# A change to a kernel

A Trainium2 kernel in Tile. Each change is traced through the code before it is run; then its result is given, and at the end why.

## The inputs

From the reference program:

~~~python
D_MODEL = 1024
BATCH = 1
SEQ = 512
DEPTH = 2
N_MIXERS = 3
POOL_WINDOWS = (2, 4, 8, 16)
POOL_GROUPS = len(POOL_WINDOWS)
POOL_GROUP_DIM = D_MODEL // POOL_GROUPS
SGU_CHUNK = 128
SGU_WIDTH = D_MODEL
SGU_HEAD_DIM = 128
SGU_HEADS = SGU_WIDTH // SGU_HEAD_DIM
MLA_HEADS = 16
MLA_Q_LORA = 256
MLA_KV_LORA = 128
MLA_NOPE = 128
MLA_ROPE = 64
MLA_V = 128
ROPE_THETA = 10000.0
Q_BLOCK = 128
D_FF = 4 * D_MODEL
RMS_EPS = 1e-6
LN_EPS = 1e-5
MAX_POS_OFFSET = 4096
N_POOL_LAYERS = len(range(0, DEPTH, N_MIXERS))
N_SGU_LAYERS = len(range(1, DEPTH, N_MIXERS))
N_MLA_LAYERS = len(range(2, DEPTH, N_MIXERS))
kernel_name = 'hybrid_pool_sgu_mla_decoder'
~~~

The reference program's inputs, by name, type and shape:

~~~text
x: float32 [1, 512, 1024]
c: float32 [1, 1024]
positions: int32 [1, 512]
ada_w: float32 [2, 1024, 6144]
ada_b: float32 [2, 6144]
norm_mix_g: float32 [2, 1024]
norm_mlp_g: float32 [2, 1024]
pool_w: float32 [1, 4, 256, 256]
pool_scale: float32 [1, 1024]
sgu_w_in: float32 [1, 1024, 2048]
sgu_ln_g: float32 [1, 1024]
sgu_ln_b: float32 [1, 1024]
sgu_w_s: float32 [1, 8, 128, 128]
sgu_b_s: float32 [1, 8, 128]
sgu_w_out: float32 [1, 1024, 1024]
mla_w_dq_dkv: float32 [0, 1024, 448]
mla_q_norm_g: float32 [0, 256]
mla_kv_norm_g: float32 [0, 128]
mla_w_uq: float32 [0, 256, 3072]
mla_w_ukv: float32 [0, 128, 4096]
mla_w_o: float32 [0, 2048, 1024]
mlp_w1: float32 [2, 1024, 4096]
mlp_w2: float32 [2, 4096, 1024]
final_g: float32 [1024]
~~~

## The kernel

This version passes the check below. Parts that the changes do not touch are left out, as marked.

~~~python
from contextlib import ExitStack
import concourse.bass as bass
import concourse.tile as tile
from concourse import mybir
from concourse._compat import with_exitstack
F32 = mybir.dt.float32
F32R = mybir.dt.float32r
AF = mybir.ActivationFunctionType
ALU = mybir.AluOpType
PSUM = bass.MemoryType.PSUM
PE = mybir.EngineType.PE
P = 128
D = 1024
S = 512
KD = D // P
NT = S // P
HEADS = 8
# ... lines 18 to 24 stand in the diff
V_C, V_ADAB, V_MIX, V_MLP, V_N = 0, 8, 104, 120, 136
def c_sc(n, k):
    return 24 * n + 2 * k
def c_sh(n, k):
    return 24 * n + 2 * k + 1
# ... lines 30 to 63 stand in the diff
        if words % LINE:
            pool.tile([P, words % LINE], F32, name="shift", tag=f"shift{len(shifts)}", bufs=1)
            shifts.append(words)
    shifts = []
    def f32(t):
        return t.bitcast(F32)
    def bank(name, pool=None):
# ... lines 71 to 77 stand in the diff
    G.memset(mhalf, -0.5)
    ident = cp.tile([P, P], F32, name="ident")
    G.memset(ident, 0.0)
    G.affine_select(out=ident, in_=ident, compare_op=ALU.not_equal, fill=1.0, base=0, pattern=[[-1, P]], channel_multiplier=1)
    mods = [cp.tile([P, 48], F32, name=f"mods{i}") for i in range(2)]
    scl = [[cp.tile([P, KD], F32, name=f"scl{i}{n}") for n in range(2)] for i in range(2)]
    GAP = 16
    shift(big, BASE - GAP)
# ... lines 86 to 92 left out
    cb = big.tile([P, D], F32, name="cb")
    gb_ = [big.tile([P, D], F32, name="gb", tag="gb")]
    def X(t):
        return x_[t // 2][:, t % 2]
    def H(k, c):
        return h_[0][:, 0, k, c], h_[0][:, 1, k, c]
    shift(sm, 64)
    def mod(i, c):
# ... lines 101 to 113 stand in the diff
        for q in range(n):
            c = slice(D // n * q, D // n * (q + 1))
            A.activation(h[:, c], r[:, c], AF.Copy)
# ... lines 117 to 132 left out
    def mm3(o, w, m, first, last, two=None, half=None, **kw):
# ... lines 134 to 139 left out
        T.matmul(o, wh, ml, start=False, stop=False, **kw)
        for c in (slice(0, two), slice(two, None)) if two else (ALL,):
            T.matmul(o[:, c], wh, mh[:, c], start=False, stop=last and c.stop is None, **kw)
    def finish_mods(i, b, pm):
        V.tensor_tensor(mods[i][:, 2 * b : 2 * b + 2], pm, vec[:, V_ADAB + 48 * i + 2 * b : V_ADAB + 48 * i + 2 * b + 2], ALU.add)
        n, q = divmod(b, 12)
        if q < 8:
            g0 = (V_MIX, V_MLP)[n] + 8 * i + q
            V.scalar_tensor_tensor(scl[i][n][:, q : q + 1], mod(i, 2 * b), 1.0, vec[:, g0 : g0 + 1], ALU.add, ALU.mult)
# ... lines 149 to 155 stand in the diff
        if j == 0:
            pmv[i, b] = sm.tile([P, 2], F32, name="pmv", tag="pmv")
        if late:
            A.activation(pmv[i, b][:, j : j + 1], f32(latest[0])[:, 0:1], AF.Copy)
        V.scalar_tensor_tensor(r, r, 1.0, cb, ALU.mult, ALU.mult, accum_out=pmv[i, b][:, j : j + 1])
        if j == 1:
            finish_mods(i, b, pmv.pop((i, b)))
    def get_gb():
        return big.tile([P, D], F32, name="ada", tag="gb")
    def late_gb():
        r = get_gb()
        A.activation(r[:, 0:1], f32(latest[0])[:, 0:1], AF.Copy)
        return r
# ... lines 169 to 175 stand in the diff
    def spread_cols(cols, name):
        po = bank("pb")[0:KD, 0:P]
        T.transpose(po, cols, ident)
        r = sm.tile([KD, P], F32, name="line", tag="line", bufs=1)
        A.activation(r, po, AF.Copy)
        line = dram.tile([KD, P], F32, name=name)
        G.dma_start(line, r)
        gb_[0] = big.tile([P, D], F32, name="gb", tag="gb")
        G.dma_start(gb_[0], line.rearrange("(o k) p -> o (k p)", o=1).to_broadcast([P, D]))
    def power(v, n):
        r = sm.tile([P, n], F32, name="rr", tag=f"rr{n}")
        G.tensor_tensor(r, v, mhalf[:, 0:n], ALU.pow)
        return r
    def rsqrt(src, mul, eps, n):
# ... lines 190 to 196 stand in the diff
        return ytile(name).rearrange("p t d -> p (t d)").rearrange("p (k s) -> p k s", k=KD)
    xf = featurewise("xf")
    with (
        tc.tile_pool(name="st", bufs=1) as st,
        tc.tile_pool(name="st2", bufs=2) as st2,
        tc.manual_schedule(engines={mybir.EngineType.DVE, mybir.EngineType.Activation, mybir.EngineType.SP}),
# ... lines 203 to 209 stand in the diff
            G.memset(band[:, :, g], 1.0 / (2 << g))
        m = band.rearrange("p n g w -> p (n g) w")
        G.affine_select(out=m, in_=m, compare_op=ALU.is_ge, fill=0.0, base=0, pattern=[[0, 8], [1, W]], channel_multiplier=-1)
        for g in range(4):
            m = band[:, :, g]
            G.affine_select(out=m, in_=m, compare_op=ALU.is_ge, fill=0.0, base=(2 << g) - 1, pattern=[[0, 2], [-1, W]], channel_multiplier=1)
        edge = st.tile([P, 16], F32, name="edge")
# ... lines 217 to 233 left out
        ca = st.tile([P, KD], F32, name="ca")
        A.activation(ca, vec[:, V_C : V_C + KD], AF.Silu)
        cab = st.tile([P, KD, P], F32, name="cab")
# ... lines 237 to 249 left out
        bandr = st.tile([P, NT, 4, W], F32, name="bandr")
        rt = []
        def rms():
# ... lines 253 to 259 left out
        tiles, taken, nslot = {}, {tag: [] for tag in ("w4", "wh", "wl")}, [0]
        queue = LOADS.split()
        pw = st.tile([P, KD, 256], F32, name="pw")
        def places(name):
            kind = name.rstrip("0123456789")
            if kind == "n" and int(name[1]) > 1:
                return slots[0:1]
            return [slots[(nslot[0] + j) % len(slots)] for j in range({"ag": 2, "m": 1, "gt": 1, "n": 1}.get(kind, 0))]
        def load(name):
            kind, d = name.rstrip("0123456789"), [int(c) for c in name if c.isdigit()]
# ... lines 270 to 285 stand in the diff
            def free(pool, tag):
                bufs = 3 if pool is w4 else 5
                return len(taken[tag]) < bufs or taken[tag][-bufs]
            while queue and all(free(*at) for at in places(queue[0])):
                load(queue.pop(0))
        def take(name, j=0):
            r, tag, n = tiles.pop((name, j))
            taken[tag][n] = True
            return r
        def column(name, out):
            r = take(name)
            V.scalar_tensor_tensor(r, r, 1.0, cb, ALU.mult, ALU.mult, accum_out=out)
        b0 = st.tile([P, KD], F32, name="b0")
# ... lines 299 to 305 stand in the diff
            V.tensor_tensor(mods[0][:, c], pm4[g], vec[:, V_ADAB + c.start : V_ADAB + c.stop], ALU.add)
            V.scalar_tensor_tensor(scl[0][0][:, k], mods[0][:, c.start : c.stop : 2], 1.0, vec[:, V_MIX + k.start : V_MIX + k.stop], ALU.add, ALU.mult)
            sh = mods[0][:, c.start + 1 : c.stop : 2]
            V.scalar_tensor_tensor(b0[:, k], sh, win * (1.0 / win), sh, ALU.mult, ALU.subtract)
        pgs, dgs = {}, {}
        def gm(g):
            po = pgs[g] = bank("pg", xz)[:, 0:256]
# ... lines 313 to 355 left out
        def add(g, h):
            c = slice(256 * g, 256 * g + 256)
            V.tensor_tensor(x_[h][:, :, c], x_[h][:, :, c], pos.pop((g, h)), ALU.add)
        def sums_of(g, t, on=A):
# ... lines 360 to 373 left out
        def n_(k, j):
            if k not in pm2:
                pm2[k] = sm.tile([P, 2], F32, name="pm2", tag="pmv")
            column(f"n{k}{j}", pm2[k][:, j : j + 1])
        def n_fin(k):
            for q in range(2):
                c, b = c_sc(1, k) + q, V_ADAB + c_sc(1, k) + q
                A.activation(mod(0, c), pm2[k][:, q : q + 1], AF.Identity, bias=vec[:, b : b + 1])
            g = vec[:, V_MLP + k : V_MLP + k + 1]
# ... lines 383 to 389 stand in the diff
            A.activation(wk[k][1], wk[k][0], AF.Copy)
        def sweep_lo(k):
            V.tensor_tensor(wk[k][2], wk[k][0], f32(wk[k][1]), ALU.subtract)
        s3 = sm.tile([P, NT], F32, name="s3", tag="s3", bufs=1)
        diag = st.tile([P, NT, P], F32, name="diag")
        ht, rbs = {}, []
        def sum3():
            V.tensor_reduce(s3, ssg[:, :, 0:3], mybir.AxisListType.X, ALU.add)
            V.tensor_scalar(s3, s3, RMS_EPS, None, ALU.add)
        def tot():
            V.tensor_tensor(s3, s3, ssg[:, :, 3], ALU.add)
            rt.append(power(s3, NT))
        def spread_norms():
# ... lines 403 to 415 left out
        def norm_lo(k):
            h, l = H(k, ALL)
            V.scalar_tensor_tensor(l, ht[k], mod(0, c_sh(1, k)), f32(h), ALU.add, ALU.subtract)
        def norm_32(k):
            A.activation(xf[:, k], ht.pop(k), AF.Identity, bias=mod(0, c_sh(1, k)))
        work = dict(
            rowc=lambda: spread_row(cb, 0, AF.Silu),
            rowp=lambda: spread_row(psb, 2, AF.Copy),
            cab=lambda: V.tensor_copy(cab, ca.unsqueeze(2).to_broadcast([P, KD, P])),
# ... lines 425 to 431 stand in the diff
            on_v, op = op.endswith("V"), op.rstrip("V")
            kind, d = op.rstrip("0123456789"), [int(c) for c in op if c.isdigit()]
            work[kind](*d, *([V] if on_v else []))
            loads()
        sweep = [bank("po", xz) for _ in range(SWEEP - 4)] + [bank("po") for _ in range(4)]
        busy("sweep", sweep[0])
        for k in range(KD):
# ... lines 439 to 454 left out
            fs = [slice(P * f, P * f + P) for f in range(SWEEP)]
            for f in range(EARLY):
                o = sweep[f].rearrange("p (s h) -> p s h", h=2)
                T.matmul(o, wl[:, fs[f]], xh, start=(k == 0), stop=False)
                T.matmul(o, wh[:, fs[f]], xh, start=False, stop=False)
            for f in range(EARLY):
                o = sweep[f].rearrange("p (s h) -> p s h", h=2)
                T.matmul(o, wh[:, fs[f]], xl, start=False, stop=(k == KD - 1))
# ... lines 463 to 470 stand in the diff
    CHAIN = {5: (0, 1), 6: (1, 1), 4: (1, 0)}
# ... lines 472 to 488 stand in the diff
            def y(t, dh):
                if not y_:
                    y_.append(ytile("y"))
                return y_[0][:, t, S * dh : S * dh + S]
            def square(t):
                A.activation(t, t, AF.Square)
# ... lines 495 to 518 left out
            def a_parts(step):
# ... lines 520 to 524 left out
                if step == 0:
                    first, half = slice(0, 256), slice(256, 512)
# ... lines 527 to 540 left out
            def a_sums(step):
# ... lines 542 to 548 left out
                first, half = slice(0, 256), slice(256, 512)
# ... lines 550 to 572 left out
            def s_prep(u):
# ... lines 574 to 576 left out
                def add(o, r, n):
                    G.dma_start(o, w1b[quad_at(c, j), r, n], accum_op=ALU.add)
                t = b(0, 0)
                if m in (5, 6):
                    V.tensor_tensor(t, t, b(*CHAIN[m]), ALU.add)
                if m == 5:
                    add(b(0, 1), 1, 1)
                wb = b(1, 1) if m == 3 else b(1, 0) if m == 2 else b(0, 1) if m == 7 else t
                w = split(wb)
# ... lines 586 to 595 stand in the diff
                return w
            XS, ZS = [], []
            def s_run(u, w):
# ... lines 599 to 623 left out
                A.activation(t, po if m == 4 else t, AF.Relu)
                square(t)
            held = {}
# ... lines 627 to 633 stand in the diff
            def p_prep(u):
                c, m = u
                B = held
                def s_tile(name):
                    return su.tile([P, 4, 2, P], F32, name=name, tag=name)
                if m == 1:
                    wb = B["t"] = b_of(c, 0, 0, True)
                    a = quad(c, 0, 0)
                elif m == 5:
                    wb = B["t"]
                    a = B["s"] = s_tile("s")
                    V.tensor_tensor(a, quad(c, 1, 0), quad(c, 1, 1), ALU.subtract)
                elif m == 6:
                    wb = B["t"]
# ... lines 648 to 653 left out
                elif m == 3:
                    wb = b_of(c, 1, 1)
                    a = B.pop("s")
                    V.tensor_tensor(a, quad(c, 0, 1), a, ALU.add)
                elif m == 7:
                    wb = B.pop("b12")
                    a = B.pop("u")
                elif m == 2:
                    wb = b_of(c, 1, 0)
                    a = quad(c, 0, 1)
                else:
                    wb = B.pop("t")
# ... lines 666 to 670 left out
                nxt = {1: 5, 5: 6, 6: 4}.get(m)
# ... lines 672 to 724 left out
            kept = {}
            def q_run(u, o):
                dh, t = u
                end = (i, dh, t) == (1, 1, NT - 1)
# ... lines 729 to 731 left out
                for c in range(0, S, n):
                    po = bank("pm", xz)
                    for k in range(KD):
                        w = cut(pairs(wq[dh][k // 2], k % 2), ALL, slice(c // 2, (c + n) // 2))
                        two = S // 2 if narrow[0] and k == KD - 1 and n == S else None
                        mm3(po[:, 0:n], cut(o, ALL, k), w, k == 0, k == KD - 1, two)
                    last(t, S * dh + c, n, po[:, 0:n], None if end else y(t, dh))
                if dh and t == 2:
                    ending()
            done = first(put)
# ... lines 742 to 749 stand in the diff
                    units.append(("p", (c, m)))
                    units += fs[0:n]
                    fs = fs[n:]
            units += [("q", (dh, t)) for dh in range(2) for t in range(NT)]
            prep = {"f": f_prep, "s": s_prep, "p": p_prep, "q": q_prep}
            run = {"f": f_run, "s": s_run, "p": p_run, "q": q_run}
            def items(kind, u):
# ... lines 757 to 763 stand in the diff
                    m += 1
                return m
            ready = {}
            extra, at = list(extra), 0
            for n, (kind, u) in enumerate(units):
                for m in range(n, ahead(n)):
                    if m not in ready:
                        ready[m] = prep[units[m][0]](units[m][1])
                while at < len(extra) and extra[at][0] <= n:
                    extra[at][1]()
                    at += 1
                if i == 0:
                    for step in range(5):
# ... lines 777 to 787 stand in the diff
        xt = X(t)[:, c0 : c0 + n]
        if y is not None:
            V.tensor_tensor(y, y, src, ALU.add)
        V.tensor_tensor(tmp, src if y is None else y, gb_[0][:, c0 : c0 + n], ALU.mult)
        V.tensor_tensor(xt, xt, tmp, ALU.add)
        if t not in sums:
            sums[t] = sm.tile([P, 4], F32, name="sums", tag=f"sums{t}", bufs=1), []
        s, cs = sums[t]
        A.activation(tmp, xt, AF.Square, scale=D**-0.5, accum_out=s[:, len(cs) : len(cs) + 1])
# ... lines 797 to 801 left out
    def rms(t):
# ... lines 803 to 836 left out
    def modulation(q, get):
        return lambda: ada_tile(*column_at(q), ada_load(ada1[q], get))
    def modulation_late(q, n, get, wait=4):
        r = []
        return [(n, lambda: r.append(ada_load(ada1[q], get))), (n + wait, lambda: ada_tile(*column_at(q), r[0], True))]
    def ending0():
        h_[0] = hparts(0)
# ... lines 844 to 851 stand in the diff
        w = [split(raw4(src[q].rearrange("p a b -> p (a b)"))) for q in range(4)]
        return lambda k: pairs(w[k // 2], k % 2)
    with (
        tc.tile_pool(name="lp", bufs=1) as lp,
        tc.tile_pool(name="up", bufs=8) as up,
        tc.tile_pool(name="gp", bufs=8) as gp,
        tc.tile_pool(name="ur", bufs=2) as ur,
    ):
        v4 = ytile("v")
# ... lines 861 to 869 stand in the diff
        for ch in range(2):
            wv = blocks(w_v[ch])
            for hf in range(2):
                ts = (2 * hf, 2 * hf + 1)
                pos = {t: bank("po", xz) for t in ts}
                for k in range(KD):
                    for t in ts:
                        mm3(pos[t], H(k, tok[t]), wv(k), k == 0, k == KD - 1)
                    if k == LATE and (ch, hf) == (0, 0):
                        normed(1, 1, 0)
                for t in ts:
                    A.activation(vt[t][:, ch], pos[t], AF.Gelu)
        for t in range(NT):
# ... lines 883 to 890 left out
            for n, op in ((0, ALU.mult), (1, ALU.add)):
                V.tensor_tensor(v, v, lnt[:, n].rearrange("p (a b) -> p a b", a=2), op)
        u, gt, wu = {}, {}, {}
        ex = [modulation(q, get4) for q in range(24, 32)]
        ex += [lambda: spread_cols(mods[1][:, c_g(0, 0) : c_g(0, 0) + KD], "gainm")]
        ex += [modulation(q, get4) for q in range(32, 36)]
        def do_u(n):
# ... lines 898 to 904 stand in the diff
            for k in range(KD):
                mm3(po, cut(wv, ALL, k), apart(H(k, ALL)), k == 0, k == KD - 1)
            u[n] = up.tile([P, S], F32, name="u", tag="u")
            A.activation(in_row(u[n]), in_turn(po), AF.Gelu)
            for _ in range(3):
                if ex:
                    ex.pop(0)()
        def do_mix(hd):
            po = bank("po", xz)
            ch, c0 = hd // 4, P * (hd % 4)
# ... lines 915 to 929 left out
        for dh in range(2):
            wo = blocks(w_o[dh])
            early = 6 if dh == 0 else KD
# ... lines 933 to 946 left out
    def first1(put):
# ... lines 948 to 951 left out
        for hf in range(2):
            c = slice(256 * hf, 256 * hf + 256)
            for f in range(n):
                for k in range(KD):
                    mm3(pos[f][:, c], cut(wf[f], ALL, k), apart(H(k, c)), k == 0, k == KD - 1)
                if f == n - 2 and hf == 0:
                    normed(1, 1, 1)
                    spill(1)
        for f in range(n):
            put(f, pos[f].rearrange("p (r c) -> p r c", r=2))
        return n
# ... lines 963 to 969 stand in the diff
        c = slice(c0, c0 + n)
        if t < NT - 1:
            if end:
                r = rms(t)
# ... lines 974 to 989 stand in the diff
def _ada_columns():
    tiles = []
    for n in range(2):
        sh, sc, g = (8 * (3 * n + m) for m in range(3))
        for k in range(KD):
            tiles += [sc + k, sh + k]
        tiles += [g + k for k in range(KD)]
    return tiles
def _lay_out(inp):
    import numpy as np
    def f(name):
        return np.asarray(inp[name], dtype=np.float32)
    def cols(v):
        return v.reshape(-1, P).T
    def fmajor(w, ct):
        return w.reshape(KD, P, -1, ct).transpose(2, 1, 0, 3).reshape(-1, P, KD * ct)
    def halves(w):
        return w.reshape(4, 2, P, 2, S // 2, 2).transpose(3, 0, 2, 5, 1, 4).reshape(2, 4, P, 2, S)
    order = _ada_columns()
    d = {}
    d["xtok"] = f("x")[0].reshape(NT, P, D)
    adab = f("ada_b").reshape(2, 48, P)[:, order]
    d["vecs"] = np.concatenate([cols(v) for v in (f("c"), adab, f("norm_mix_g"), f("norm_mlp_g"))], axis=1)
    d["rows"] = np.stack([f("c")[0], adab[0, 16:24].reshape(-1), f("pool_scale")[0]])
    d["fgrow"] = f("final_g")
# ... lines 1015 to 1029 stand in the diff
    win = f("sgu_w_in")[0]
    d["w_v"] = halves(win[:, D:])
    d["w_u"] = fmajor(win[:, :D], P)
    d["w_o"] = halves(f("sgu_w_out")[0])
    d["wsT"] = f("sgu_w_s")[0].transpose(2, 0, 1)
    d["lnp"] = np.concatenate([f("sgu_ln_g")[0], f("sgu_ln_b")[0]])
    d["bs"] = f("sgu_b_s")[0].reshape(-1)
    return {k: np.ascontiguousarray(v) for k, v in d.items()}
def kernel(**inputs):
# ... lines 1039 to 1042 left out
    for name, a in _lay_out(inputs).items():
        arrays[f"in_{name}"] = a
        args.append(nc.dram_tensor(f"in_{name}", a.shape, mybir.dt.from_np(a.dtype), kind="ExternalInput").ap())
    args.append(nc.dram_tensor("out_0", (4, P, 2, S), F32, kind="ExternalOutput").ap())
# ... lines 1047 to 1051 left out
~~~

## The check

Each version is built for the chip and then run in the instruction-level simulator with its race detector on. The run must end, and the outputs must be finite and agree with the reference within bounds. A version can fail by a data race, a semaphore race, a deadlock, NaN or inf, wrong values, a read of memory that it has not written, or a refusal by the build. The simulator fills memory that was never written with NaN and refuses most reads of bytes that still belong to an earlier tile. Tile gives a tile its slot at its first write; tiles of one tag take their slots in the order in which the code first writes them, while other ready work may be reordered; a deadlock over slots is found when the kernel is built. The race detector takes semaphore waits and drains, with what follows from them, as order. Queue order serves between TensorE's matmuls and transposes, except in the row-tile case below; on another engine it does not order a compute instruction's write after an earlier compute instruction's read, whatever the distance. It also counts as data races, when nothing orders them, two engines on one PSUM bank and 32-partition quadrant, reads included; two matmuls from different row tiles of one tiling mode into one bank and quadrant; and two Pool instructions in which different Q7 cores both read or both write the same 16 partitions, the cores being counted from each operand's start partition. A wait on an engine's compute instruction covers its earlier compute instructions. Most reads of SBUF or PSUM bytes last written under another tensor's name are refused, padding included.

## Change 1, to the kernel above

~~~diff
--- before.py
+++ after.py
@@ -18,7 +18,7 @@
 RMS_EPS = 1e-6
 LN_EPS = 1e-5
 SWEEP = 7
-LATE = 5
+LATE = 6
 LINE = 128
 SHIFT = {"o": 64, "q": 0, "g": 0}
 BASE = 32
@@ -30,34 +30,272 @@
 def c_g(n, k):
     return 24 * n + 16 + k
 LOADS = """
-    x m20 ag2 m22 m21 m23 gt11 pw2 gt10 m12 m10 m13 m11 m33 ag0 m01 pw1 m02 m00 m03 m32 m30 ag3 pw0 m31
-    n11 pw3 raw0 n00 n21 n01 raw1
+    x m20 ag2 m22 m21 m23 gt11 pw2 gt10 m12 m10 m13 m11 m33 ag0 m01 pw1 m02 m00 m03 m32 m30 ag3 pw0 m31 n11 pw3 raw0 n00 n21 n01 raw1
 """
 WORK = """
-    cab edge sq0 rowc sq2 sq3 sq1V rms m20 m22 rowp m21 m23 gt11 fin2 bandr gm2 win2 we2 gt10 pd2 win1 m12
-    pr2 win3 m10 gc1 m11 bc1 ad21 m13 gm0 ad20 sm23 fin1 m33 we1 pd1 win0 m01 sm22 m02 m00 m03 pr1 ad10
-    fin0 pd0 m32 gm3 m30 we0 pr0 m31 fin3 sm10 pd3 ad11 we3 sm21 sm11 hi0 pr3 sm20 ad00 sm13 sm12 sm01
-    ad01 sm02 sm03 n00 tn2 sm00 tn0 ad30 s3 ad31 n01 sm30 sm31 sm33 sm32 td2 tot td0 tn3 nf0 n21 n11 tn1
-    diag td3 td1 lo0
+    cab edge sq0 rowc sq2 sq3 sq1V rms m20 m22 rowp m21 m23 gt11 fin2 bandr gm2 win2 we2 gt10 pd2 win1 m12 pr2 win3 m10 gc1 m11 bc1 ad21 m13 gm0 ad20 sm23 fin1 m33 we1 pd1 win0 m01 sm22 m02 m00 m03 pr1 ad10 fin0 pd0 m32 gm3 m30 we0 pr0 m31 fin3 sm10 pd3 ad11 we3 sm21 sm11 hi0 pr3 sm20 ad00 sm13 sm12 sm01 ad01 sm02 sm03 n00 tn2 sm00 tn0 ad30 s3 ad31 n01 sm30 sm31 sm33 sm32 td2 tot td0 tn3 nf0 n21 n11 tn1 diag td3 td1 sp0 sp1 lo0
 """
 GM = [0, 2, 3]
 GT = [1]
+MP = (0, 3)
 BUSY = {"rowc": 10, "gm2": 7, "win2": 3, "gm3": 2, "rb": 2, "sweep": 4}
 EARLY = 2
-COLUMNS = (0, 5, 8, 11, 14, 17, 20, 23, 26, 29, 32, 35, 38, 41, 44, 47, 50, 53, 56, 64, 64, 64, 64, 64)
-A_PARTS = (0, 0, 1, 3, 4)
+COLUMNS = (0, 5, 8, 11, 13, 16, 19, 22, 25, 28, 30, 33, 36, 39, 42, 45, 47, 50, 53, 61, 61, 61, 61, 61)
+LEAD = dict(SP=0.0, POOL=0.0, ACT=9.0, DVE=9.0, PE=13.0, fresh=7.0)
+A_PARTS = (0, 0, 1, 2, 7)
+class Plan:
+    HOP = 0.08
+    QUEUED = 2.5
+    SPARE = 3.0
+    def __init__(self):
+        self.ops, self.on, self.allocs, self.caps, self.fresh = [], False, {}, {}, set()
+    def engine(self, real, name, pools=None):
+        plan = self
+        class Proxy:
+            def __getattr__(_, attr):
+                f = getattr(real, attr)
+                if not callable(f) or attr[0].isupper():
+                    return f
+                def call(*a, **kw):
+                    if not plan.on:
+                        return f(*a, **kw)
+                    plan.record(name, attr, f, a, kw)
+                return call
+        return Proxy()
+    def pool(self, real, fresh=False):
+        plan = self
+        class Pool:
+            def tile(_, *a, **kw):
+                t = real.tile(*a, **kw)
+                if plan.on:
+                    plan.allocs.setdefault(t.tensor.tag, []).append(t.tensor.name)
+                    plan.caps[t.tensor.tag] = t.tensor.bufs or t.tensor.tag_meta.bufs
+                    if fresh:
+                        plan.fresh.add(t.tensor.tag)
+                return t
+        return Pool()
+    def record(self, name, attr, f, a, kw):
+        aps = [x for x in a if hasattr(x, "tensor")]
+        out = [kw["out"]] if "out" in kw else aps[:1]
+        ins = [x for x in aps if x is not out[0]] + [x for k, x in kw.items() if k not in ("out", "accum_out") and hasattr(x, "tensor")]
+        if "accum_out" in kw:
+            out.append(kw["accum_out"])
+        self.ops.append((name, attr, lambda: f(*a, **kw), out, ins, kw))
+    @staticmethod
+    def words(ap):
+        import numpy as np
+        if ap.space == bass.MemoryType.DRAM:
+            return np.zeros(1, dtype=np.int64)
+        (ps, _), *free = ap.ap
+        n = np.zeros(1, dtype=np.int64) + (int(ap.offset) % ps if ps else int(ap.offset))
+        for step, count in free:
+            if step:
+                n = (n[:, None] + np.arange(count) * step).reshape(-1)
+        return n
+    @staticmethod
+    def cost(name, attr, out, ins, kw):
+        n = max(x.free_size() for x in out + ins)
+        psum = any(x.space == PSUM for x in out + ins)
+        if attr == "dma_start":
+            mb = out[0].free_size() * out[0].partition_size() / 2**18
+            return (5.05 * mb, 3.6 + 4.8 * mb) if kw.get("accum_op") else (2.7 * mb, 0.9 + 5.2 * mb)
+        if name == "PE":
+            n = out[0].free_size()
+            t = max((n + 6) / 2400, 0.1117) if ins[0].dtype == F32R else 2 * max((n + 6) / 2400, 0.1055)
+            return t, t + 0.165
+        if name == "DVE":
+            t = n / 960 + 0.065
+            return t, t + 0.09
+        if name == "ACT":
+            t = n / 1200 + (0.05 if psum else 0.095)
+            return t, t + 0.112
+        return (0.75, 0.8) if n < 4 else (n / 950 + 0.1, n / 950 + 0.12)
+    def graph(self):
+        import numpy as np
+        wrote, reads = {}, {}
+        self.preds, self.tiles = [], []
+        for i, (name, attr, _, out, ins, kw) in enumerate(self.ops):
+            preds, tiles = set(), []
+            for ap, w in [(x, False) for x in ins] + [(x, True) for x in out]:
+                key = ap.tensor.name
+                if getattr(ap.tensor, "tag", None) is None:
+                    continue
+                if key not in tiles:
+                    tiles.append(key)
+                at = self.words(ap)
+                if key not in wrote:
+                    n = 1
+                    for d in ap.tensor.shape:
+                        n *= d
+                    wrote[key], reads[key] = np.full(n, -1), []
+                preds.update(np.unique(wrote[key][at]).tolist())
+                if w:
+                    hit = np.zeros(len(wrote[key]), dtype=bool)
+                    hit[at] = True
+                    kept = []
+                    for j, r in reads[key]:
+                        h = hit[r]
+                        if h.any():
+                            preds.add(j)
+                        if not h.all():
+                            kept.append((j, r[~h]))
+                    reads[key] = kept
+                    wrote[key][at] = i
+                else:
+                    reads[key].append((i, at))
+            preds = {j for j in preds if j >= 0 and j != i and not (name == "PE" and self.ops[j][0] == "PE")}
+            self.preds.append(preds)
+            self.tiles.append(tiles)
+    def run(self, lead):
+        import heapq
+        ops, caps, self.on = self.ops, self.caps, False
+        self.graph()
+        N = len(ops)
+        cost = [self.cost(o[0], o[1], o[3], o[4], o[5]) for o in ops]
+        tag, users = {}, {}
+        for i, o in enumerate(ops):
+            for ap in o[3] + o[4]:
+                if ap.tensor.name in self.tiles[i]:
+                    tag[ap.tensor.name] = ap.tensor.tag
+                    users.setdefault(ap.tensor.name, []).append(i)
+        users = {t: sorted(set(u)) for t, u in users.items()}
+        order = {t: [x for x in a if x in users] for t, a in self.allocs.items()}
+        before = {t: [x for x in users if tag[x] == t and x not in order.get(t, [])] for t in order}
+        succs = [[] for _ in ops]
+        for i, p in enumerate(self.preds):
+            for j in p:
+                succs[j].append(i)
+        for t, a in order.items():
+            a = before[t] + a
+            n = caps[t]
+            for k in range(n, len(a)):
+                first = users[a[k]][0]
+                over = sorted((x for x in a[:k] if users[x][-1] < first), key=lambda x: users[x][-1])
+                spare = max(0, n - 1 - (k - len(over)))
+                for x in over[: len(over) - spare][-n:]:
+                    for j in users[x]:
+                        succs[j].append(first)
+        t, at = lead["PE"], {}
+        for i, o in enumerate(ops):
+            if o[0] == "PE":
+                at[i] = t
+                t += cost[i][0]
+        late = [0.0] * N
+        for i in range(N - 1, -1, -1):
+            x = min([late[j] - cost[j][1] for j in succs[i] if j > i], default=t + 20)
+            if i in at:
+                x = min(x, at[i] + cost[i][1])
+            late[i] = x
+        left = [len(p) for p in self.preds]
+        when = [0.0] * N
+        done = [None] * N
+        start = [None] * N
+        ready = {e: [] for e in ("PE", "DVE", "ACT", "POOL", "SP")}
+        pe = [i for i, o in enumerate(ops) if o[0] == "PE"]
+        ppos = 0
+        opened, nxt, held, togo = set(), {t: 0 for t in order}, {t: len(before[t]) for t in order}, {x: len(u) for x, u in users.items()}
+        place = {x: (t, k) for t, a in order.items() for k, x in enumerate(a)}
+        def fits(i):
+            need = {}
+            for x in self.tiles[i]:
+                if x in place and x not in opened:
+                    t, k = place[x]
+                    if t in self.fresh and now < lead["fresh"] or k != nxt[t] + need.get(t, 0) or held[t] + need.get(t, 0) >= caps[t]:
+                        return False
+                    need[t] = need.get(t, 0) + 1
+            return True
+        events, now, free, queue = [], 0.0, {e: lead[e] for e in ready}, 0.0
+        for x in lead.values():
+            heapq.heappush(events, (x, -1))
+        for i in range(N):
+            if any(ap.space == PSUM and ap.tensor.name not in place for ap in ops[i][3] + ops[i][4]):
+                when[i] = lead["PE"]
+            if not left[i] and ops[i][0] != "PE":
+                heapq.heappush(ready[ops[i][0]], (late[i], i))
+        count = 0
+        while count < N:
+            moved = True
+            while moved:
+                moved = False
+                for e in ready:
+                    if free[e] > now + 1e-9 or e == "SP" and queue > now + self.QUEUED:
+                        continue
+                    if e == "PE":
+                        pick = pe[ppos] if ppos < len(pe) and not left[pe[ppos]] and when[pe[ppos]] <= now + 1e-9 and fits(pe[ppos]) else None
+                    else:
+                        pick, back = None, []
+                        while ready[e]:
+                            k, i = heapq.heappop(ready[e])
+                            if when[i] <= now + 1e-9 and fits(i):
+                                pick = i
+                                break
+                            back.append((k, i))
+                        for x in back:
+                            heapq.heappush(ready[e], x)
+                    if pick is None:
+                        continue
+                    i = pick
+                    if e == "PE":
+                        ppos += 1
+                    for x in self.tiles[i]:
+                        if x in place and x not in opened:
+                            t, _ = place[x]
+                            opened.add(x)
+                            nxt[t] += 1
+                            held[t] += 1
+                    start[i] = now
+                    if ops[i][1] == "dma_start":
+                        issue = 0.85 if e == "POOL" else 0.35
+                        free[e] = now + issue
+                        queue = max(queue, now + issue) + cost[i][0]
+                        end = max(queue + 1.8, now + cost[i][1]) + 0.7
+                        heapq.heappush(events, (queue - self.QUEUED + 0.01, -1))
+                    else:
+                        free[e] = now + cost[i][0]
+                        end = now + cost[i][1]
+                    heapq.heappush(events, (free[e], -1))
+                    heapq.heappush(events, (end, i))
+                    moved = True
+            if not events:
+                stuck = [(e, ops[r[0][1]][1]) for e, r in ready.items() if r]
+                raise RuntimeError(f"nothing to do at {now}: {stuck} {count} of {N}")
+            now, i = heapq.heappop(events)
+            if i < 0:
+                continue
+            done[i] = now
+            count += 1
+            for x in self.tiles[i]:
+                togo[x] -= 1
+                if not togo[x] and tag[x] in held and (x in opened or x in before[tag[x]]):
+                    held[tag[x]] -= 1
+            for j in succs[i]:
+                if i in self.preds[j]:
+                    left[j] -= 1
+                    hop = now + (0.0 if ops[i][0] == ops[j][0] else self.HOP)
+                    if ops[i][1] == "dma_start" and ops[j][1] == "scalar_tensor_tensor" and late[j] > now + 2 * self.SPARE:
+                        hop = now + self.SPARE
+                    when[j] = max(when[j], hop)
+                    if hop > now:
+                        heapq.heappush(events, (hop, -1))
+                    if not left[j] and ops[j][0] != "PE":
+                        heapq.heappush(ready[ops[j][0]], (late[j], j))
+        for i in sorted(range(N), key=lambda i: (start[i], i)):
+            ops[i][2]()
+        self.ops, self.allocs, self.caps, self.fresh = [], {}, {}, set()
 @with_exitstack
 def decoder_kernel(ctx: ExitStack, tc: tile.TileContext, xtok, vecs, rows, fgrow, ada0, adag, ada1, pool_w, w1s, w1, w1f, w1b, w2, w2e, w_v, w_u, w_o, wsT, lnp, bs, out):
     nc = tc.nc
-    V, A, G, T = nc.vector, nc.scalar, nc.gpsimd, nc.tensor
+    plan = Plan()
+    V, A, G, T, Y = (plan.engine(e, n) for e, n in ((nc.vector, "DVE"), (nc.scalar, "ACT"), (nc.gpsimd, "POOL"), (nc.tensor, "PE"), (nc.sync, "SP")))
+    ORDERED = {mybir.EngineType.DVE, mybir.EngineType.Activation, mybir.EngineType.SP, mybir.EngineType.Pool}
     ctx.enter_context(tc.manual_schedule(engines={PE}))
-    big = ctx.enter_context(tc.tile_pool(name="big", bufs=1))
-    w4 = ctx.enter_context(tc.tile_pool(name="w4", bufs=3))
-    wts = ctx.enter_context(tc.tile_pool(name="wts", bufs=5))
-    cp = ctx.enter_context(tc.tile_pool(name="cp", bufs=1))
-    sm = ctx.enter_context(tc.tile_pool(name="sm", bufs=3))
-    ps = ctx.enter_context(tc.tile_pool(name="ps", bufs=4, space=PSUM))
-    xz = ctx.enter_context(tc.tile_pool(name="xz", bufs=4, space=PSUM))
+    big = plan.pool(ctx.enter_context(tc.tile_pool(name="big", bufs=1)))
+    w4 = plan.pool(ctx.enter_context(tc.tile_pool(name="w4", bufs=3)))
+    wts = plan.pool(ctx.enter_context(tc.tile_pool(name="wts", bufs=5)))
+    cp = plan.pool(ctx.enter_context(tc.tile_pool(name="cp", bufs=1)))
+    sm = plan.pool(ctx.enter_context(tc.tile_pool(name="sm", bufs=3)))
+    ps = plan.pool(ctx.enter_context(tc.tile_pool(name="ps", bufs=4, space=PSUM)))
+    xz = plan.pool(ctx.enter_context(tc.tile_pool(name="xz", bufs=4, space=PSUM)))
     ALL = slice(None)
     tok = [slice(P * t, P * t + P) for t in range(NT)]
     def shift(pool, words):
@@ -71,7 +309,7 @@
         pool = pool or ps
         return pool.tile([P, S], F32, name=name, tag="mm" if pool is ps else "xz")
     vec = cp.tile([P, V_N], F32, name="vec")
-    nc.sync.dma_start(vec, vecs)
+    Y.dma_start(vec, vecs)
     ones = cp.tile([P, P], F32, name="ones")
     V.memset(ones, 1.0)
     mhalf = cp.tile([P, 4], F32, name="mhalf")
@@ -101,13 +339,13 @@
         return mods[i][:, c : c + 1]
     def raw4(src):
         r = w4.tile([P, D], F32, name="raw", tag="w4")
-        nc.sync.dma_start(r, src)
+        Y.dma_start(r, src)
         return r
     def wtile(tag, dt=F32R):
         return wts.tile([P, D], dt, name=tag, tag=tag)
+    latest = [None]
     def wpair():
         return wtile("wh"), wtile("wl")
-    latest = [None]
     def split(r, n=1):
         h, l = wpair()
         latest[0] = h
@@ -149,7 +387,7 @@
     pmv = {}
     def ada_load(src, get):
         r = get()
-        nc.sync.dma_start(r, src)
+        Y.dma_start(r, src)
         return r
     def ada_tile(i, t, r, late=False):
         b, j = divmod(t, 2)
@@ -169,7 +407,7 @@
     def get4():
         return w4.tile([P, D], F32, name="ada", tag="w4")
     h32, xd = [], []
-    dram = ctx.enter_context(tc.tile_pool(name="dram", bufs=1, space=bass.MemoryType.DRAM))
+    dram = plan.pool(ctx.enter_context(tc.tile_pool(name="dram", bufs=1, space=bass.MemoryType.DRAM)))
     def spill(h, queue=G):
         xd.append(dram.tile([P, 2, D], F32, name=f"xd{h}{len(h32)}"))
         queue.dma_start(xd[h], x_[h])
@@ -190,7 +428,7 @@
         v = sm.tile([P, n], F32, name="rv", tag=f"rv{n}")
         V.tensor_scalar(v, src, mul, eps, ALU.mult, ALU.add)
         return power(v, n)
-    vy = ctx.enter_context(tc.tile_pool(name="vy", bufs=1))
+    vy = plan.pool(ctx.enter_context(tc.tile_pool(name="vy", bufs=1)))
     def ytile(name):
         return vy.tile([P, NT, D], F32, name=name, tag="y")
     def featurewise(name):
@@ -203,7 +441,7 @@
     ):
         row = st.tile([P, D], F32, name="row")
         for r in range(3):
-            (nc.sync, nc.scalar)[r > 0].dma_start(row[32 * r : 32 * r + 1], rows[r : r + 1])
+            (Y, A)[r > 0].dma_start(row[32 * r : 32 * r + 1], rows[r : r + 1])
         W = P + 16
         band = st.tile([P, 2, 4, W], F32, name="band")
         for g in range(4):
@@ -270,16 +508,16 @@
             for j, (pool, tag) in enumerate(places(name)):
                 r = pool.tile([P, D], F32, name="ada", tag=tag) if pool is w4 else wtile(tag, F32)
                 src = {"ag": lambda g: adag[GM.index(g), j], "m": lambda g, q: ada0[4 * g + q], "gt": lambda g, q: ada0[32 + 2 * GT.index(g) + q], "n": lambda k, q: ada0[16 + 2 * k + q]}[kind]
-                nc.sync.dma_start(r, src(*d))
+                Y.dma_start(r, src(*d))
                 tiles[name, j] = r, tag, len(taken[tag])
                 taken[tag].append(False)
                 nslot[0] += kind != "n" or d[0] <= 1
             if kind == "x":
                 for t in range(NT):
-                    nc.sync.dma_start(X(t), xtok[t])
+                    Y.dma_start(X(t), xtok[t])
             elif kind == "pw":
                 c = slice(2 * d[0], 2 * d[0] + 2)
-                nc.sync.dma_start(pw[:, c], pool_w[:, c])
+                Y.dma_start(pw[:, c], pool_w[:, c])
             elif kind == "raw":
                 sweep_load(d[0])
         def loads():
@@ -299,7 +537,14 @@
         pm4 = [sm.tile([P, 4], F32, name="pm4", tag=f"pm4{g}", bufs=1) for g in range(4)]
         pmg = [sm.tile([P, 2], F32, name="pmg", tag=f"pmg{g}", bufs=1) for g in range(4)]
         def m(g, j):
-            column(f"m{g}{j}", pm4[g][:, j : j + 1])
+            if g not in MP:
+                column(f"m{g}{j}", pm4[g][:, j : j + 1])
+                return
+            if j == 0:
+                pm4[g] = bank("pm4")[:, 0:4]
+            r = take(f"m{g}{j}").rearrange("p (k c) -> p k c", k=KD)
+            for k in range(KD):
+                T.matmul(pm4[g][:, j : j + 1], r[:, k], ca[:, k : k + 1], start=(k == 0), stop=(k == KD - 1))
         def fin(g):
             win = 2 << g
             c, k = slice(4 * g, 4 * g + 4), slice(2 * g, 2 * g + 2)
@@ -383,7 +628,7 @@
             A.activation(scl[0][1][:, k : k + 1], mod(0, c_sc(1, k)), AF.Identity, scale=g, bias=g)
         def sweep_load(k):
             r = st2.tile([P, D], F32, name="raw", tag="raw")
-            nc.sync.dma_start(r[:, 0 : P * SWEEP], w1s[k])
+            Y.dma_start(r[:, 0 : P * SWEEP], w1s[k])
             wk[k] = [r[:, 0 : P * SWEEP]]
         def sweep_hi(k):
             wk[k] += [t[:, LINE - GAP : LINE - GAP + P * SWEEP] for t in wpair()]
@@ -425,7 +670,7 @@
             sq=lambda t, on=A: squares(ss[:, t : t + 1], t, slice(0, D), on),
             sm=sums_of, rms=rms, edge=edges, bandr=bands, m=m, n=n_, nf=n_fin, fin=fin, gm=gm, gt=gt, gc=gc, bc=bc, we=we,
             win=windows, pd=pooled, pr=product, ad=add, tn=turn, td=turned, s=lambda _: sum3(), tot=tot,
-            diag=spread_norms, hi=sweep_hi, lo=sweep_lo,
+            diag=spread_norms, hi=sweep_hi, lo=sweep_lo, sp=lambda h: spill(h, A),
         )
         loads()
         for op in WORK.split():
@@ -463,8 +708,6 @@
             for f in range(EARLY, SWEEP):
                 mm3(sweep[f], ((wh[:, fs[f]], wl[:, fs[f]])), (xh, xl), k == 0, k == KD - 1)
         first_column = [ada_load(ada1[0], get_gb)]
-        for h in range(2):
-            spill(h, nc.scalar)
     ORDER = (1, 5, 6, 3, 7, 2, 4)
     ORDER2 = (1, 2, 5, 6, 3, 7, 4)
     IN_X = (1, 6, 7, 4)
@@ -472,17 +715,20 @@
     def parts(o, a):
         A.activation(o[0], a, AF.Copy)
         V.tensor_tensor(o[1], a, f32(o[0]), ALU.subtract)
-    FROM = (2, 2)
+    FROM = (3, 2)
     def mlp(i, first, extra, last, ending):
         with (
-            tc.tile_pool(name="gq", bufs=3) as gq,
-            tc.tile_pool(name="su", bufs=1) as su,
-            tc.tile_pool(name="pad0", bufs=1) as pad0,
-            tc.tile_pool(name="op", bufs=2) as op,
-            tc.tile_pool(name="pad1", bufs=1) as pad1,
-            tc.tile_pool(name="w2p", bufs=3) as w2p,
-            tc.tile_pool(name="hx", bufs=1) as hx,
+            tc.tile_pool(name="gq", bufs=3) as gq_,
+            tc.tile_pool(name="su", bufs=1) as su_,
+            tc.tile_pool(name="pad0", bufs=1) as pad0_,
+            tc.tile_pool(name="op", bufs=2) as op_,
+            tc.tile_pool(name="pad1", bufs=1) as pad1_,
+            tc.tile_pool(name="w2p", bufs=3) as w2p_,
+            tc.tile_pool(name="hx", bufs=1) as hx_,
+            tc.manual_schedule(engines={PE} if i else ORDERED),
         ):
+            gq, su, pad0, op, pad1, w2p, hx = (plan.pool(p, True) for p in (gq_, su_, pad0_, op_, pad1_, w2p_, hx_))
+            plan.on = i == 0
             shift(pad0, SHIFT["o"])
             shift(pad1, SHIFT["q"] - SHIFT["o"])
             g, y_ = {}, []
@@ -586,10 +832,7 @@
                 if m == 6:
                     add(t, *CHAIN[4])
                 nxt = (c, j + 1) if j == 0 else (c + 1, 0)
-                if (i, c, j) == (0, 1, 0):
-                    more = {1: [(c, j, 1, 0), (c, j, 0, 1)], 2: [(c, j, 1, 1)], 3: [(*nxt, 0, 0)], 7: [(*nxt, 0, 1)], 4: [(*nxt, 1, 1)]}.get(m, [])
-                else:
-                    more = {1: [(c, j, 0, 1)], 5: [(c, j, 1, 1)], 3: [(c, j, 1, 0)], 7: [(*nxt, 0, 0)], 2: [(*nxt, 0, 1)], 4: [(*nxt, 1, 1)]}.get(m, [])
+                more = {1: [(c, j, 0, 1)], 5: [(c, j, 1, 1)], 3: [(c, j, 1, 0)], 7: [(*nxt, 0, 0)], 2: [(*nxt, 0, 1)], 4: [(*nxt, 1, 1)]}.get(m, [])
                 for at in more:
                     if at[0] < 4:
                         blk(*at)
@@ -627,7 +870,7 @@
             def b_of(c, r, n, chain=False):
                 kw = dict(name="bt", tag="bt", bufs=1) if chain else dict(name="b", tag="b", bufs=2)
                 t = w2p.tile([P, 4, S], F32, **kw)
-                nc.sync.dma_start(t, w2[i, c, r, n])
+                Y.dma_start(t, w2[i, c, r, n])
                 return t
             def b_add(t, c, r, n):
                 G.dma_start(t, w2[i, c, r, n], accum_op=ALU.add)
@@ -742,8 +985,13 @@
             units = [("f", (0, f)) for f in range(done, 8)]
             for c in range(3):
                 early = i == 0 and c == 0
-                fs = [("s", (c + 1, j, m)) for j in range(2) for m in (ORDER2 if early and j == 0 else ORDER)]
-                lead, step = (3, (0, 3, 2, 2, 2, 2, 0)) if early else (2, (1, 2, 3, 2, 2, 2, 0))
+                fs = []
+                for j in range(2):
+                    if 2 * c + 2 + j < FROM[i]:
+                        fs += [("f", (c + 1, 4 * j + f)) for f in range(4)]
+                    else:
+                        fs += [("s", (c + 1, j, m)) for m in ORDER]
+                lead, step = (2, (1, 1, 2, 2, 1, 2, 0)) if early else (2, (1, 2, 3, 2, 2, 2, 0))
                 units += fs[0:lead]
                 fs = fs[lead:]
                 for m, n in zip(ORDER2, step):
@@ -757,7 +1005,7 @@
                 return {"f": 1, "s": 1, "p": 2, "q": 4 if u[1] == 0 else 0}[kind]
             def ahead(n):
                 m, s = n + 1, items(*units[n])
-                while m < len(units) and m < n + 5:
+                while i and m < len(units) and m < n + 5:
                     s += items(*units[m])
                     if s > 5 and m > n + 1:
                         break
@@ -777,11 +1025,13 @@
                         if A_PARTS[step] == n:
                             a_parts(step)
                 narrow[:] = [units[n + 1 : n + 2] and (units[n + 1][0] in "sf" or i and units[n + 1] == ("q", (1, NT - 1)))]
-                run[kind](u, ready[n])
+                run[kind](u, ready.pop(n))
                 if i and kind == "f":
                     a_sums(u[1] - 4)
                 if u == (3, 1, 4):
                     reload()
+            if plan.on:
+                plan.run(LEAD)
     sums = {}
     def gated(t, c0, n, src, y=None):
         tmp = sm.tile([P, S], F32, name="tmp", tag="tmp")[:, 0:n]
@@ -844,8 +1094,8 @@
         normed(0, 1, 0)
     ex = [(0, lambda: ada_tile(*column_at(0), first_column[0]))]
     for q in range(1, 19):
-        ex += modulation_late(q, COLUMNS[q], get_gb, min(4, COLUMNS[q + 1] - COLUMNS[q]))
-    ex += [(59, lambda: spread_cols(mods[0][:, c_g(1, 0) : c_g(1, 0) + KD], "gain0"))]
+        ex.append((COLUMNS[q], modulation(q, get_gb)))
+    ex += [(56, lambda: spread_cols(mods[0][:, c_g(1, 0) : c_g(1, 0) + KD], "gain0"))]
     ex += [(n, modulation(q, get4)) for q, n in enumerate(COLUMNS) if q >= 19]
     mlp(0, first0, ex, gated, ending0)
     def blocks(src):
@@ -861,9 +1111,9 @@
         vt = [v4[:, t].rearrange("p (a b) -> p a b", a=2) for t in range(NT)]
         lnt = lp.tile([P, 2, D], F32, name="lnt")
         wb = lp.tile([P, 2, HEADS, P], F32, name="wsbs")
-        nc.sync.dma_start(lnt, lnp.rearrange("(o a b) -> o a b", o=1, a=2).to_broadcast([P, 2, D]))
-        nc.sync.dma_start(wb[:, 0], wsT)
-        nc.sync.dma_start(wb[:, 1], bs.rearrange("(o a b) -> o a b", o=1, a=HEADS).to_broadcast([P, HEADS, P]))
+        Y.dma_start(lnt, lnp.rearrange("(o a b) -> o a b", o=1, a=2).to_broadcast([P, 2, D]))
+        Y.dma_start(wb[:, 0], wsT)
+        Y.dma_start(wb[:, 1], bs.rearrange("(o a b) -> o a b", o=1, a=HEADS).to_broadcast([P, HEADS, P]))
         G.affine_select(
             out=wb[:, 0], in_=wb[:, 0], compare_op=ALU.is_ge, fill=0.0, base=0, pattern=[[0, HEADS], [1, P]], channel_multiplier=-1
         )
@@ -898,7 +1148,7 @@
             for q in range(n, min(n + 3, KD)):
                 if q not in wu:
                     r = ur.tile([P, D], F32, name="ur", tag="ur")
-                    nc.sync.dma_start(r, w_u[q])
+                    Y.dma_start(r, w_u[q])
                     wu[q] = split(r)
             po = bank("po")
             wv = wu[n][0].rearrange("p (k c) -> p k c", k=KD), wu[n][1].rearrange("p (k c) -> p k c", k=KD)
@@ -963,7 +1213,7 @@
     fgb = []
     def load_fg():
         fgb.append(w4.tile([P, D], F32, name="fgb", tag="w4"))
-        nc.sync.dma_start(fgb[0], fgrow.rearrange("(o a) -> o a", o=1).to_broadcast([P, D]))
+        Y.dma_start(fgb[0], fgrow.rearrange("(o a) -> o a", o=1).to_broadcast([P, D]))
     def last1(t, c0, n, src, y):
         gated(t, c0, n, src, y)
         end = c0 + n == D
@@ -974,16 +1224,16 @@
                 for j in range(2):
                     c = slice(S * j, S * j + S)
                     V.scalar_tensor_tensor(X(t)[:, c], X(t)[:, c], r, fgb[0][:, c], ALU.mult, ALU.mult)
-                    nc.sync.dma_start(out[t, :, j], X(t)[:, c])
+                    Y.dma_start(out[t, :, j], X(t)[:, c])
         elif not end:
             V.tensor_tensor(X(t)[:, c], X(t)[:, c], fgb[0][:, c], ALU.mult)
         else:
             r = rms(t)
             A.activation(X(t)[:, 0:S], X(t)[:, 0:S], AF.Copy, scale=r)
-            nc.scalar.dma_start(out[t, :, 0], X(t)[:, 0:S])
+            A.dma_start(out[t, :, 0], X(t)[:, 0:S])
             V.scalar_tensor_tensor(X(t)[:, c], X(t)[:, c], r, fgb[0][:, c], ALU.mult, ALU.mult)
             V.tensor_scalar(X(t)[:, S:c0], X(t)[:, S:c0], r, None, ALU.mult)
-            nc.sync.dma_start(out[t, :, 1], X(t)[:, S:D])
+            Y.dma_start(out[t, :, 1], X(t)[:, S:D])
     ex = [x for q in range(8) for x in modulation_late(48 + q, 8 + 5 * q, late_gb if q == 0 else get_gb)]
     ex += [(58, lambda: spread_cols(mods[1][:, c_g(1, 0) : c_g(1, 0) + KD], "gain1"))]
     mlp(1, first1, ex, last1, lambda: None)
@@ -1015,15 +1265,17 @@
     aw = f("ada_w").reshape(2, D, 48, P)[:, :, order]
     v0 = aw[0].transpose(1, 2, 0)
     d["ada0"] = np.concatenate([v0[0:16], v0[24:40]] + [v0[16 + 2 * g : 18 + 2 * g] for g in GT])
+    for t in [4 * g + j for g in MP for j in range(4)]:
+        d["ada0"][t] = aw[0][:, t].reshape(KD, P, P).transpose(1, 0, 2).reshape(P, D)
     d["adag"] = aw[0][:, 16:24].reshape(2, 4, P, 4, 256).transpose(3, 0, 2, 1, 4)[GM]
     d["ada1"] = np.concatenate([v0[40:48], aw[1].transpose(1, 2, 0)])
     d["pool_w"] = f("pool_w")[0].reshape(8, P, 256).transpose(1, 0, 2)
     w1 = f("mlp_w1")
     d["w1s"] = w1[0].reshape(KD, P, -1)[:, :, 0 : P * SWEEP]
-    d["w1"] = fmajor(w1[0][:, : 2 * S], P)
+    d["w1"] = fmajor(w1[0][:, : 3 * S], P)
     d["w1f"] = fmajor(w1[1][:, :D], P)
-    w1b = np.concatenate([w1[0][:, 2 * S :], w1[1][:, D:]], axis=1)
-    d["w1b"] = w1b.reshape(2, 4, P, 12, 2, 256).transpose(3, 0, 4, 2, 1, 5).reshape(12, 2, 2, P, D)
+    w1b = np.concatenate([w1[0][:, 3 * S :], w1[1][:, D:]], axis=1)
+    d["w1b"] = w1b.reshape(2, 4, P, 11, 2, 256).transpose(3, 0, 4, 2, 1, 5).reshape(11, 2, 2, P, D)
     w2 = f("mlp_w2").reshape(2, 4, 2, 2, 2, P, 2, S // 2, 2)
     d["w2"] = w2[:, 0:3].transpose(0, 1, 2, 6, 5, 3, 8, 4, 7).reshape(2, 3, 2, 2, P, 4, S)
     d["w2e"] = np.stack([halves(w[3 * D :]) for w in f("mlp_w2")])
~~~

### Trace

**Step 1. Hunks in order.**
- Constants: `LATE` 5 to 6. `SWEEP` stays 7.
- `LOADS`: joined on one line, same names.
- `WORK`: same order, with `sp0 sp1` added before `lo0`.
- New `MP = (0, 3)`. `COLUMNS`, `A_PARTS` and `LEAD` are changed or new.
- New class `Plan`: proxies engines and pools, records operations while `on`, and later reissues them.
- The engine names V, A, G, T, Y become proxies. The pools big, w4, wts, cp, sm, ps and xz are wrapped.
- `nc.sync` becomes `Y` throughout.
- `m(g, j)`: groups 0 and 3 move from VectorE to TensorE matmuls into `pm4[g]`.
- `sp` spills `x_` on the Activation queue, and the old spill loop after the sweep is removed.
- `FROM` is (3, 2). The `mlp` pools are wrapped and its units are rearranged. `ahead` is shortened and `plan.run(LEAD)` ends layer 0.
- `ex` uses `modulation` in place of `modulation_late`.
- `_lay_out`: `ada0` rows 0 to 3 and 12 to 15 are relaid. `w1` and `w1b` are split at `3 * S`.

**Step 2. The proxies outside the planned part.** `plan.on` is False until `mlp(0, ...)`. The inner `call` then does `return f(*a, **kw)`, and `Pool.tile` returns the real tile. `bank` compares `pool is ps` against the same wrapped object, and `free` compares `pool is w4` in the same way. Code before `mlp` therefore issues instructions in plain Python order, and the build sees them directly.

**Step 3. Does the relaid `ada0` suit a matmul?** `aw[0][:, t]` is [1024, 128]. `.reshape(KD, P, P).transpose(1, 0, 2)` gives [p, k, c], and the reshape gives [128, 1024]. In the kernel, `r[:, k]` is the [128, 128] block with contraction row p and output column c. `ca[:, k : k + 1]` is [128, 1], the silu of element 128k + p. Eight products with `start=(k == 0)` and `stop=(k == KD - 1)` sum over 1024 rows. The rows listed are 0, 1, 2, 3, 12, 13, 14, 15, and `ada0[4 * g + q]` reads exactly those for groups 0 and 3. The columns `v0[t]` used the same `order`, so the values are right. Both operands are F32 in SBUF, with the tile of `r` made by `w4` or `wtile(tag, F32)`.

**Step 4. Where do these matmuls write?** Before any `m`, `pm4 = [sm.tile([P, 4], F32, name="pm4", tag=f"pm4{g}", bufs=1) for g in range(4)]` makes four tiles. The pool is `sm`, made without `space=`, so all four are in SBUF. In `m` the replacement is conditional:

`if j == 0: pm4[g] = bank("pm4")[:, 0:4]`

Only a call with j = 0 installs a PSUM tile. Every other call uses what `pm4[g]` already holds. Is j = 0 the first call of its group?

**Step 5. Running `WORK` by hand.** The loop is `for op in WORK.split():`, with `kind` the letters, `d` the digits, and `work[kind](*d, ...)` called at once. `plan.on` is False there, so nothing reorders the calls.
- First trips of kind `m`: m20, m22, m21, m23, then m12, m10, m11, m13. Groups 2 and 1 are outside `MP` and take `column`, on VectorE into SBUF, as before.
- The next is `m33`, after `fin1`. `d` is [3, 3], so g = 3 and j = 3. Group 3 is in `MP`, so the early return is not taken. `j == 0` is false. `pm4[3]` is still the `sm` tile.
- The call is then `T.matmul(pm4[3][:, 3:4], r[:, 0], ca[:, 0:1], start=True, stop=False)` with an output in SBUF.
- Next, `m01`: g = 0 and j = 1, again before `m00`, with the `sm` tile of group 0. `m02` does the same, then `m00` replaces `pm4[0]`, and `m03` goes to PSUM.
- Later, `m32` writes the SBUF tile, `m30` replaces `pm4[3]`, and `m31` goes to PSUM.

So five calls of eight precede or miss the bank: m33, m01, m02 and m32 are aimed at SBUF, which corrects that count to four. The other four reach PSUM.

**Step 6. Is an SBUF output legal?** The Trainium skill's PSUM page states that TensorE has no SBUF write port and that its only output path is PSUM. The operand is therefore illegal for its engine. No printed line catches it or routes it elsewhere, and `T` simply forwards to `nc.tensor.matmul`.

**Step 7. If the build let it through, what would follow?** `fin(3)` reads `pm4[3]` with four columns from the bank made at `m30`. Only columns 0 and 1 of that tile were written, by m30 and m31. Columns 2 and 3 would hold bytes not written under this name. `fin(0)` would likewise find columns 1 and 2 missing. That is a read of unwritten memory, but it comes after the illegal output.

**Step 8. The spills.** `sp0` splits to kind `sp`, digit 0, and `spill(0, A)` then appends `xd` index 0. `sp1` appends index 1, as the old loop did. All `ad` entries precede both, so `x_` holds its final sums by then in code order. This place holds.

**Step 9. Unit counts in `mlp`.** For i = 0 and c = 0: at j = 0, 2 < 3 gives four `f`, and at j = 1, 3 < 3 is false and gives seven `s`. The total is 11, with lead 2 and steps 1+1+2+2+1+2+0 = 9, so all are placed. For c = 1 or 2: 14 = 2 + 12, with 1+2+3+2+2+2+0 = 12. For i = 1, `FROM` 2 gives 14 on every trip, since 2 < 2 is false.

**Step 10. Weight layout.** `w1[0][:, 3 * S :]` has 4096 - 1536 = 2560 columns and `w1[1][:, D:]` has 3072. The sum 5632 is 11 x 512, which matches `reshape(2, 4, P, 11, 2, 256)`. The bodies of `quad_at` and `f_prep` are left out, so their indices stay open.

**Step 11. The planner.** `Plan.run` raises an error when nothing can proceed, and its order decides slot waits in layer 0. It runs only at the end of `mlp(0, ...)`, long after `m33` has been emitted. Whatever it does comes later.

**Step 12. Weighing.** The SBUF output of the `m33` matmul is certain and independent of any schedule, and it is met while the kernel is being built. The unwritten columns read by `fin3` and `fin0` rank second, and would show only if the builder did not check the matmul's output memory. The planner and the omitted index functions are possible later faults. The forecast is a refusal by the build at the first matmul of `m33`.

Verdict before the run: the build refuses it (chance of passing: 4 in 100).

### Result

The version was refused by the build.

~~~text
AssertionError: assertion failed: out_space == MemoryType::PSUM
  line 1300, in kernel: decoder_kernel(tc, *args)
  line 679, in decoder_kernel: work[kind](*d, *([V] if on_v else []))
  line 547, in m: T.matmul(pm4[g][:, j : j + 1], r[:, k], ca[:, k : k + 1], start=(k == 0), stop=(k == KD - 1))
  line 61, in call: return f(*a, **kw)
~~~

## Trying a fix

Steps 4 to 6 found this: the message's out_space assertion, at its line 547, is the matmul of m33, sent into the sm tile because only j == 0 takes a bank. WORK also reaches m01, m02 and m32 first. Every product needs a PSUM output, and fin needs all four columns together; copying each finished column to SBUF supplies both and holds no bank until fin.

~~~diff
--- before.py
+++ after.py
@@ -541,9 +541,9 @@
                 column(f"m{g}{j}", pm4[g][:, j : j + 1])
                 return
-            if j == 0:
-                pm4[g] = bank("pm4")[:, 0:4]
+            po = bank("pm4")[:, 0:1]
             r = take(f"m{g}{j}").rearrange("p (k c) -> p k c", k=KD)
             for k in range(KD):
-                T.matmul(pm4[g][:, j : j + 1], r[:, k], ca[:, k : k + 1], start=(k == 0), stop=(k == KD - 1))
+                T.matmul(po, r[:, k], ca[:, k : k + 1], start=(k == 0), stop=(k == KD - 1))
+            V.tensor_copy(pm4[g][:, j : j + 1], po)
         def fin(g):
             win = 2 << g
~~~

Each of the eight columns now accumulates in a PSUM tile of its own, and VectorE fills all four columns of both SBUF tiles before fin, in any order of j. The new cost is eight short claims on the four mm slots, each released by its copy, so a slot deadlock looks unlikely. The larger risk is a second fault so far hidden: the planner's order over slots, or the left-out index functions under FROM (3, 2). Chance of passing: 62 in 100.

The patched version deadlocked.

~~~text
DeadlockException: Deadlock detected!
Tile pm4_407 (needed by I-408, InstMatmult from kernel.py::61) is waiting for a slot of tag 'mm' of pool 'ps' (bufs=4); all of that tag's slots are held by pq_325, pq_330, pq_397, pq_402.
Tile ada_656 (needed by I-657, InstDMACopy from kernel.py::61) is waiting for a slot of tag 'w4' of pool 'w4' (bufs=3); all of that tag's slots are held by ada_270, ada_384, ada_386.
If the tiles on a line above must be live at the same time, raise bufs= for their tag or give some of them another tag.
  line 1299, in kernel: with tile.TileContext(nc) as tc:
~~~

### A second try, on top of the first

The run shows the first fault gone and one that it hid: the first patch fell short on slots. The mm holders pq_397 and pq_402 lie four instructions apart, and pm4_407 follows at once. In WORK only m01 stands directly behind a window op, win0, so these are likely its two banks, and pq_325 and pq_330 those of win3; windows is left out. Neither pd0 nor pd3 has come by m01, so all four slots are held. I-408 waits for pd0's reads, pd0 needs fin0, VectorE waits in front of fin0 at the column copy, and TensorE is ordered too. The w4 line likely follows, as its tiles await their products. Change 1 set this off by giving m01 a bank. m02, m00 and m03 meet the same wall. The repair can run all four before win0 claims its banks; win0 is needed only at pd0.

~~~diff
--- before.py
+++ after.py
@@ -34,5 +34,5 @@
 """
 WORK = """
-    cab edge sq0 rowc sq2 sq3 sq1V rms m20 m22 rowp m21 m23 gt11 fin2 bandr gm2 win2 we2 gt10 pd2 win1 m12 pr2 win3 m10 gc1 m11 bc1 ad21 m13 gm0 ad20 sm23 fin1 m33 we1 pd1 win0 m01 sm22 m02 m00 m03 pr1 ad10 fin0 pd0 m32 gm3 m30 we0 pr0 m31 fin3 sm10 pd3 ad11 we3 sm21 sm11 hi0 pr3 sm20 ad00 sm13 sm12 sm01 ad01 sm02 sm03 n00 tn2 sm00 tn0 ad30 s3 ad31 n01 sm30 sm31 sm33 sm32 td2 tot td0 tn3 nf0 n21 n11 tn1 diag td3 td1 sp0 sp1 lo0
+    cab edge sq0 rowc sq2 sq3 sq1V rms m20 m22 rowp m21 m23 gt11 fin2 bandr gm2 win2 we2 gt10 pd2 win1 m12 pr2 win3 m10 gc1 m11 bc1 ad21 m13 gm0 ad20 sm23 fin1 m33 we1 pd1 m01 sm22 m02 m00 m03 win0 pr1 ad10 fin0 pd0 m32 gm3 m30 we0 pr0 m31 fin3 sm10 pd3 ad11 we3 sm21 sm11 hi0 pr3 sm20 ad00 sm13 sm12 sm01 ad01 sm02 sm03 n00 tn2 sm00 tn0 ad30 s3 ad31 n01 sm30 sm31 sm33 sm32 td2 tot td0 tn3 nf0 n21 n11 tn1 diag td3 td1 sp0 sp1 lo0
 """
 GM = [0, 2, 3]
~~~

With win0 behind m03, likely only the two banks of win3 are held while the four group 0 columns run, so each finds a slot. win0 still precedes pd0 and ad00, and the order of takes matches LOADS as before. m33 was not named in the deadlock, and m32, m30 and m31 follow pd0. What remains is the reading of the left-out windows body, and the planner's slot order and indices in layer 0, still untested. Chance of passing: 66 in 100.

The patched version passed the check.

The run confirms that the reordered version builds and agrees with the reference; it was not run on a chip. The patch cures both faults and keeps the eight products on TensorE. It gives up the early place of `win0` and adds eight VectorE copies. That `pq_325` and `pq_330` belong to `win3` and `pq_397` and `pq_402` to `win0`, and that `win0` is needed only at `pd0`, are guesses at left-out lines. "only m01 stands directly behind a window op" is false: `m12` follows `win1` and `m10` follows `win3`; m01 is the only one of groups 0 and 3. "Change 1 set this off by giving m01 a bank" is false too: in change 1 only j = 0 took a bank, so m01 kept its SBUF tile, and the first patch gave it a bank. The change's own `m00` also claimed a bank between `win0` and `pd0`. The second patch leaves the order of takes unchanged, but that order does not match `LOADS` exactly: `LOADS` has m13 before m11, and `WORK` has m11 first.

## Why change 1 failed

The rule is that TensorE writes only PSUM; the assertion enforces it, and the Trainium skill's PSUM page agrees. Before the change `column` on VectorE, which may write SBUF, protected these tiles.

The second fault has a slot rule. A tile's first write waits until a slot of its tag is free, and a slot comes free only after the last use of the tile in it. Where all slots of the tag are held and the last use in each needs the waiting write, or stands, in an ordered queue, behind an instruction that itself needs it, none of them can run, and the build reports a deadlock. The SBUF columns claimed no PSUM slot, so the old kernel could place them between a window operation and its reader.

On a chip. The build refuses this version, so no program exists and nothing reaches a chip.

The trace in hindsight. Steps 4 to 6 decided the first fault, and they hold. Step 5 says "five calls of eight precede or miss the bank"; they are four, as its own next words correct. The unwritten columns of step 7 recount correctly but were never run, and the patched version fills all four. The trace did not count the slots of tag `mm`, so it missed the deadlock behind the refusal. Steps 10 and 11 left `quad_at`, `f_prep` and the planner open; with the patched version they raised no fault in the check.

To carry over. When an accumulation moves to TensorE and its PSUM tile is allocated on one particular index, walk the actual work order to see that this index is called first in each group, and check which pool the placeholder tile came from. Then count, at each place in that order, which tiles already hold the slots of the tag that the new tile needs. If all are held, check that the last use of one of them can run without waiting for the new tile.
